# A change to a kernel

A Trainium2 kernel in Tile. Each change is traced through the code before it is run; then its result is given, and at the end why.

## The inputs

From the reference program:

~~~python
D_MODEL = 1024
BATCH = 1
SEQ = 512
DEPTH = 2
N_EVEN = (DEPTH + 1) // 2
N_ODD = DEPTH // 2
MLA_HEADS = 8
MLA_Q_RANK = 384
MLA_KV_RANK = 256
MLA_NOPE = 64
MLA_ROPE = 32
MLA_V = 64
MLA_QK = MLA_NOPE + MLA_ROPE
Q_BLOCK = 128
RET_HEADS = 8
RET_DK = 64
RET_DV = 64
RET_CHUNK = 128
RET_DECAY_BASE = 5.0
GLA_HEADS = 4
GLA_DK = 128
GLA_DV = 256
GLA_GATE_RANK = 16
GLA_TAU = 16.0
GLA_CHUNK = 64
D_FF = 2816
CONV_W = 3
ROPE_THETA = 10000.0
EPS = 1e-6
EVEN_SPLIT = (MLA_Q_RANK, MLA_KV_RANK, MLA_ROPE,
              RET_HEADS * RET_DK, RET_HEADS * RET_DK, RET_HEADS * RET_DV, RET_HEADS * RET_DV)
EVEN_IN = MLA_Q_RANK + MLA_KV_RANK + MLA_ROPE + 2 * RET_HEADS * RET_DK + 2 * RET_HEADS * RET_DV
EVEN_OUT = MLA_HEADS * MLA_V + RET_HEADS * RET_DV
ODD_SPLIT = (GLA_HEADS * GLA_DK, GLA_HEADS * GLA_DK, GLA_HEADS * GLA_DV, GLA_HEADS * GLA_DV,
             GLA_GATE_RANK, GLA_GATE_RANK)
ODD_OUT = GLA_HEADS * GLA_DV
D_MIX = D_MODEL
FOX_HEADS = 8
N_GROUPS = 4
def setup_inputs(seed=0):
    out = dict(first_inputs(seed))
    for name, value in second_inputs(seed + 1).items():
        if name != "x":
            out[name + "_2"] = value
    return out
def setup_inputs(seed=0):
    import zlib
    import numpy as np
    out = dict(_drawn_inputs(seed))
    spreads = {}
    factors = {'mla_q_norm': 8.0,
     'mla_kv_norm': 8.0,
     'mla_q_head_norm': 8.0,
     'mla_k_head_norm': 8.0,
     'ret_out_norm': 13.175,
     'gla_b_gate_fwd': 2.996,
     'gla_b_gate_bwd': 3.142,
     'gla_out_norm': 12.255,
     'ffn_conv_b': 2.75,
     's5_a_re_2': 64.0,
     's5_a_im_2': 31.928,
     's5_log_dt_2': 36.304,
     's5_b_re_2': 45.888,
     's5_b_im_2': 49.872,
     's5_c_re_2': 48.296,
     's5_c_im_2': 51.496,
     's5_b_glu_2': 200.0,
     'mlstm_conv_b_2': 48.455,
     'mlstm_i_bias_2': 64.0,
     'moe_b_group_2': 27.109,
     'moe_b_expert_2': 27.149,
     'ffn_norm': 4.205}
    for name, (base, spread) in spreads.items():
        noise = np.random.default_rng([zlib.crc32(name.encode()), seed]).standard_normal(out[name].shape)
        drawn = base * np.exp(spread * noise) if base else spread * noise
        out[name] = jnp.asarray(drawn.astype(out[name].dtype))
    for name, factor in factors.items():
        out[name] = (out[name] * factor).astype(out[name].dtype)
    return out
~~~

## The kernel

This version passes the check below. Parts that the changes do not touch are left out, as marked.

~~~python
# ... lines 1 to 5 stand in the diff
from concourse import mybir
F32 = mybir.dt.float32
F32R = mybir.dt.float32r
BF16 = mybir.dt.bfloat16
I32 = mybir.dt.int32
ACT = mybir.ActivationFunctionType
ALU = mybir.AluOpType
AX = mybir.AxisListType
PSUM = bass.MemoryType.PSUM
P = 128
S = 512
# ... lines 17 to 20 left out
class Ctx:
    def __init__(self, tc, ctx):
        self.tc, self.nc = tc, tc.nc
        nc = tc.nc
        E = ctx.enter_context
        self.gconst = self.const = E(tc.tile_pool(name="gconst", bufs=1))
        self.res = E(tc.tile_pool(name="res", bufs=8))
        self.rings = [(E(tc.tile_pool(name="wp", bufs=2)), 2, 2)]
# ... lines 29 to 31 left out
        self.ident = self.const.tile([P, P], F32, name="ident")
# ... lines 33 to 37 left out
        self.ps = E(tc.tile_pool(name="ps", bufs=1, space=PSUM))
# ... lines 39 to 41 left out
    def pool(self, stack, name, bufs, **kw):
        return stack.enter_context(self.tc.tile_pool(name=name, bufs=bufs, reuse_waits="tile", **kw))
# ... lines 44 to 59 left out
        self.const, self.small = (self.pool(self.phases, name + n, i, side="right") for n, i in (("c", 1), ("s", 2)))
# ... lines 61 to 66 left out
    def u(self, name, shape=None, dt=F32):
        return self.up.tile([P, 512], dt, tag="u", name=name, bufs=self.nu)
    def x(self, name):
        return self.res.tile([P, 512], F32, tag="x", name=name, bufs=8)
    def h(self, name):
        return self.res.tile([P, 512], F32, tag="h", name=name, bufs=4)
# ... lines 73 to 75 left out
        return self.ps.tile([P, 512], F32, tag=tag, name=tag, bufs=2)
    def mm(self):
        return self.bank("mm")
    def tr(self):
        return self.bank("tr")
    def sm(self):
        return self.bank("sm")
    def sc(self):
        return self.bank("sc")
    def load(self, src, bufs=1, eng=None):
        if isinstance(src, Packed):
            return src.ap
        self.nl += 1
        t = self.const.tile(list(src.shape), src.dtype, name=f"c{self.nl}")
        (eng or self.nc.scalar).dma_start(t, src)
        return t
# ... lines 92 to 97 left out
    def wraw(self, name):
        pool, br, _ = self.rings[-1]
        return pool.tile([P, 2048], F32, tag="wraw", name=name, bufs=br)
    def weight(self, src, n, eng=None, parts=3):
        nc = self.nc
        pool, br, bh = self.rings[self.nw % len(self.rings)]
        raw = pool.tile([P, 2048], F32, tag="wraw", name="wraw", bufs=br)
        nc.sync.dma_start(raw[:, :n], src)
        hi = pool.tile([P, 2048], F32R, tag="whi", name="whi", bufs=bh)
# ... lines 107 to 138 left out
        for _ in range(3):
# ... lines 140 to 143 left out
    def copy(self, out, in_):
        self.nc2 += 1
        if self.nc2 % 2 or not self.turns:
            self.nc.scalar.activation(out=out, in_=in_, func=ACT.Copy)
        else:
            self.nc.vector.tensor_copy(out=out, in_=in_)
# ... lines 150 to 172 left out
        ps = self.sm()
# ... lines 174 to 177 left out
        V, ps = self.nc.vector, self.colsum(acc)
        r, v, a = (self.small.tile([P, 4], F32, tag="rms" + i, name="rms" + i) for i in "rva")
        self.nc.scalar.activation(out=r, in_=ps, func=ACT.Sqrt, scale=1.0 / n, bias=self.eps(eps))
        V.tensor_scalar(out=v, in0=ps, scalar1=-0.5 / n, scalar2=-0.5 * eps, op0=ALU.mult, op1=ALU.add)
        V.reciprocal(out=r, in_=r)
        V.tensor_tensor(out=a, in0=r, in1=r, op=ALU.mult)
        V.tensor_tensor(out=a, in0=a, in1=v, op=ALU.mult)
        V.scalar_tensor_tensor(out=r, in0=a, scalar=1.5, in1=r, op0=ALU.add, op1=ALU.mult)
# ... lines 186 to 192 left out
        ps = self.tr()
        nc.tensor.matmul(ps, self.ones, d, start=True, stop=True)
# ... lines 195 to 206 left out
def weave(*parts):
    live = [[g, n, 0] for g, n in parts]
    while live:
        p = min(live, key=lambda p: p[2] / p[1])
        p[2] += 1
        try:
            next(p[0])
        except StopIteration:
            live.remove(p)
def chain(*gens):
    for g in gens:
        yield from g
def split_g(K, xT, g):
    xh, xl = [], []
    for k in range(8):
        h, l = K.ur("xh"), K.ur("xl")
        K.split_into(h, l, xT[k], g[:, k:k + 1])
        xh.append(h)
        xl.append(l)
    return xh, xl
def norm_cols(K, xT):
    acc = K.u("acc")
    for k in range(8):
        K.sumsq_add(acc, xT[k], k == 0)
    return K.rms_cols(acc, 1024, 1e-6)
def norm_split(K, xT, g):
    acc = K.u("acc")
    for k in range(7):
        K.sumsq_add(acc, xT[k], k == 0)
# ... lines 236 to 252 stand in the diff
            pg, pv = K.mm(), K.sc()
            for c, ps in ((0, pg), (1, pv)):
                for k in range(8):
                    K.mm3(ps, wh[:, k, c, :], wl[:, k, c, :], xh[k], xl[k], k == 0, k == 7)
            gt = K.u("gt")
            nc.vector.tensor_tensor(out=gt, in0=pg, in1=rb, op=ALU.mult)
            y = K.u("y")
            nc.scalar.activation(out=y, in_=gt, func=ACT.Identity, scale=cw[:, f, 1:2], bias=cb[:, f:f + 1])
            nc.vector.scalar_tensor_tensor(out=y[:, 1:512], in0=gt[:, 0:511], scalar=cw[:, f, 0:1], in1=y[:, 1:512],
                                           op0=ALU.mult, op1=ALU.add)
            nc.vector.scalar_tensor_tensor(out=y[:, 0:511], in0=gt[:, 1:512], scalar=cw[:, f, 2:3], in1=y[:, 0:511],
                                           op0=ALU.mult, op1=ALU.add)
            nc.scalar.activation(out=y, in_=y, func=ACT.Silu)
            v = K.u("v")
            nc.vector.tensor_tensor(out=v, in0=pv, in1=rb, op=ALU.mult)
            nc.vector.tensor_tensor(out=v, in0=v, in1=y, op=ALU.mult)
            h, l = (K.small.tile([P, 512], F32R, tag="hh", name=n, bufs=NH) if j < NH // 2 else K.ur(n) for n in ("hh", "hl"))
            K.split_into(h, l, v)
            hh.append(h)
            hl.append(l)
        for d in range(8):
            wh, wl = K.weight(w_down[half, d], 1408)
            wh = wh[:, :1408].rearrange("p (k n) -> p k n", k=11)
            wl = wl[:, :1408].rearrange("p (k n) -> p k n", k=11)
            ps = (K.mm, K.sc)[d % 2]()
# ... lines 278 to 283 stand in the diff
    return np.ascontiguousarray(w.reshape(2, 11, P, 8, P).transpose(0, 3, 2, 1, 4)).reshape(2, 8, P, 1408)
def lay_col(v):
    return np.ascontiguousarray(v.reshape(-1, P).T)
TWO_PI_1 = 6.28125
TWO_PI_2 = float(np.float32(2.0 * np.pi - 6.28125))
INV_2PI = float(np.float32(1.0 / (2.0 * np.pi)))
PI_IN = 3.1415925
def sincos(K, sin, cos, ang, tmp):
# ... lines 292 to 300 left out
    nc.scalar.activation(out=cos, in_=ab, func=ACT.Sin, scale=-1.0, bias=K.eps(float(np.float32(np.pi / 2)))[0:ab.shape[0]])
def rope_tables(K, pos, inv):
    nc = K.nc
    c = K.const
    p = K.load(pos)
# ... lines 306 to 320 left out
        ps = K.mm()
# ... lines 322 to 331 left out
        ps = K.mm()[:, :n]
# ... lines 333 to 337 left out
    ps = K.mm()[:n]
# ... lines 339 to 341 left out
def bc(ap, n):
    return ap.unsqueeze(2).to_broadcast([ap.shape[0], ap.shape[1], n])
def layer0(K, xT, A, late):
# ... lines 345 to 347 left out
    small = K.small
    AD, MU, SU = ALU.add, ALU.mult, ALU.subtract
    V, G = nc.vector, nc.gpsimd
# ... lines 351 to 353 left out
    V.tensor_scalar(out=go, in0=K.load(A["ret_norm"]), scalar1=0.5, scalar2=None, op0=MU)
# ... lines 355 to 362 left out
    V.tensor_copy(out=rc, in_=rc0)
# ... lines 364 to 367 left out
    def low_rank():
        for j in range(5):
            ps, = proj_T(K, A["w_c"][j] if j else w_c0, 1, 8, xh, xl)
            h, l = K.ur("ch"), K.ur("cl")
            gg = gq[:, j:j + 1] if j < 3 else gkv[:, j - 3:j - 2]
# ... lines 373 to 377 left out
        V.tensor_copy(out=krT, in_=proj_few(K, A["w_kr"], 32, xh, xl))
    low = low_rank()
    for _ in range(2):
# ... lines 381 to 419 left out
    V.tensor_scalar(out=rtab[1], in0=rtab[0], scalar1=0.125, scalar2=None, op0=MU)
    rqT, rkT, rv = ([K.u("rT") for _ in range(4)] for _ in range(3))
    for _ in chain(ret_rows(0, rqT), ret_rows(1, rkT), ret_values()):
# ... lines 423 to 427 left out
    V.tensor_scalar(out=sr, in0=y, scalar1=1.0 / 9, scalar2=1.0 / 8, op0=MU, op1=AD)
    for i in range(7, 0, -1):
        V.tensor_tensor(out=sr, in0=sr, in1=y, op=MU)
        V.tensor_scalar(out=sr, in0=sr, scalar1=1.0 / i, scalar2=None, op0=AD)
    V.tensor_tensor(out=sr, in0=sr, in1=y, op=MU)
    V.tensor_scalar(out=sr, in0=sr, scalar1=-1.0, scalar2=None, op0=MU)
    V.tensor_scalar(out=un, in0=y, scalar1=-1.0, scalar2=1.0, op0=MU, op1=AD)
    V.tensor_scalar(out=un, in0=un, scalar1=1e-19, scalar2=None, op0=ALU.max)
    nc.scalar.activation(out=lg, in_=un, func=ACT.Ln)
    V.tensor_scalar(out=msk, in0=y, scalar1=0.0625, scalar2=None, op0=ALU.is_lt)
    V.copy_predicated(lg, msk, sr)
    it = small.tile([P, 896], I32, tag="D", name="it")
    G.iota(it, pattern=[[1, 896]], base=-384, channel_multiplier=-1)
    dp, dm = c.tile([P, 896], F32, name="dp"), c.tile([P, 896], F32, name="dm")
    G.tensor_scalar(out=dp, in0=it, scalar1=0.0, scalar2=None, op0=ALU.max)
    G.tensor_scalar(out=dm, in0=it, scalar1=-1.0, scalar2=0.0, op0=MU, op1=ALU.max)
# ... lines 444 to 450 left out
    def retention():
        for pair in range(4):
            Ds = []
            for h in (2 * pair, 2 * pair + 1):
                D = small.tile([P, 896], F32, tag="D", name="D")
# ... lines 456 to 489 left out
        ps = K.colsum(acc)
        v, r2 = small.tile([P, 4], F32, tag="sv", name="sv"), small.tile([P, 4], F32, tag="sr2", name="sr2")
        o = c.tile([P, 4], F32, name="s" + nm)
        V.tensor_tensor(out=r2, in0=rc, in1=rc, op=MU)
        V.tensor_tensor(out=v, in0=ps, in1=r2, op=MU)
        V.tensor_scalar(out=v, in0=v, scalar1=1.0 / n, scalar2=1e-6, op0=MU, op1=AD)
        r = K.rsqrt(v, 4, nm)
        V.tensor_tensor(out=o, in0=r, in1=rc, op=MU)
# ... lines 498 to 501 left out
    V.tensor_tensor(out=gqk, in0=ghq[:, 0:64], in1=ghk[:, 0:64], op=MU)
    qC, qS, kC, kS = (c.tile([P, 4, 2, 16], F32, name=n) for n in ("qC", "qS", "kC", "kS"))
    for C, Sn, gh in ((qC, qS, ghq), (kC, kS, ghk)):
# ... lines 505 to 508 left out
    pr = K.sm()
# ... lines 510 to 513 left out
    V.tensor_tensor(out=k3, in0=pr[:, :128].rearrange("p (t n) -> p t n", n=32), in1=bc(rc, 32), op=MU)
    ssr = c.tile([P, 4], F32, name="ssr")
    tk = small.tile([P, 4, 32], F32, tag="tk", name="tk", bufs=1)
    V.tensor_tensor(out=tk, in0=k3, in1=k3, op=MU)
    V.tensor_reduce(out=ssr, in_=tk, axis=AX.X, op=AD)
    kr = c.tile([P, 4, 2, 16], F32, name="kr")
    ta, tb = small.tile([P, 4, 2, 16], F32, tag="ta", name="ta", bufs=1), small.tile([P, 4, 2, 16], F32, tag="tb", name="tb", bufs=1)
    V.tensor_tensor(out=ta, in0=krr, in1=kC, op=MU)
    V.tensor_tensor(out=tb, in0=krr, in1=kS, op=MU)
    V.tensor_tensor(out=kr[:, :, 0], in0=ta[:, :, 0], in1=tb[:, :, 1], op=SU)
    V.tensor_tensor(out=kr[:, :, 1], in0=ta[:, :, 1], in1=tb[:, :, 0], op=AD)
    sk2, s22 = c.tile([P, 4], F32, name="sk2"), c.tile([P, 4], F32, name="s22")
    V.tensor_tensor(out=sk2, in0=sk, in1=sk, op=MU)
    V.tensor_tensor(out=s22, in0=sq, in1=sq, op=MU)
# ... lines 528 to 541 left out
        for t, ps in proj_N(K, A["w_ukv"][b], 512, ckh, ckl):
# ... lines 543 to 550 left out
        V.tensor_tensor(out=sn, in0=sn, in1=bc(sk2, 4), op=MU)
        V.tensor_tensor(out=sn, in0=sn, in1=bc(ssr, 4), op=AD)
        nf = sn.rearrange("p t h -> p (t h)")
        V.tensor_scalar(out=nf, in0=nf, scalar1=1.0 / 96, scalar2=1e-6, op0=MU, op1=AD)
        r = K.rsqrt(nf, 16, "rk").rearrange("p (t h) -> p t h", h=4)
        V.tensor_tensor(out=r2, in0=r, in1=bc(sk, 4), op=MU)
# ... lines 557 to 563 left out
        for t, ps in proj_N(K, A["w_uq"][b], 384, cqh, cql):
# ... lines 565 to 579 left out
        V.tensor_tensor(out=scq, in0=ssq, in1=bc(s22, 4), op=MU)
        sf = scq.rearrange("p t h -> p (t h)")
        V.tensor_scalar(out=sf, in0=sf, scalar1=1.0 / 96, scalar2=1e-6, op0=MU, op1=AD)
        r = K.rsqrt(sf, 16, "scq")
        V.scalar_tensor_tensor(out=scq, in0=r.rearrange("p (t h) -> p t h", h=4), scalar=96.0 ** -0.5, in1=bc(sq, 4), op0=MU, op1=MU)
        scf[b], scn[b] = sf, c.tile([P, 16], F32, name=f"scn{b}")
        V.tensor_scalar(out=scn[b], in0=sf, scalar1=-1.0, scalar2=None, op0=MU)
    def scores(pair, t, i, den):
        h, b = 2 * pair + i, pair // 2
        ps = K.sc()
        nc.tensor.matmul(ps, qT[h][:96, t * P:(t + 1) * P], kT[h][:96, :], start=True, stop=True)
        mx = small.tile([P, 1], F32, tag="mx", name="mx", bufs=4)
        V.tensor_reduce(out=mx, in_=ps, axis=AX.X, op=ALU.max)
        i = t * 4 + h % 4
        V.tensor_scalar(out=mx, in0=mx, scalar1=scn[b][:, i:i + 1], scalar2=None, op0=MU)
# ... lines 595 to 599 left out
    for _ in attention(K, scores, lambda t: 4, vN, ah, al):
        pass
    for _ in out(0):
        pass
def attention(K, scores, blocks, vN, ah, al, result=None):
# ... lines 605 to 613 left out
        K.nc.vector.reciprocal(out=r, in_=r)
        K.nc.vector.tensor_scalar(out=pm[u][:, :n], in0=pm[u][:, :n], scalar1=r, scalar2=None, op0=ALU.mult)
# ... lines 616 to 622 left out
    def values(u):
        pair, t, _ = units[u]
        if u % 8 == 0:
            po[pair] = K.sm()
        n = blocks(t)
        for k in range(n):
            for i in range(2):
                h = 2 * pair + i
                nc.tensor.matmul(po[pair][i * 64:i * 64 + 64, t * P:(t + 1) * P], vN[k][:, h * 64:h * 64 + 64],
                                 PT[u + i][:, k * P:(k + 1) * P], start=k == 0, stop=k == n - 1)
        if u % 8 == 6:
            ah[pair], al[pair] = result(), result()
            K.split_into(ah[pair], al[pair], po[pair])
# ... lines 636 to 647 left out
        for d, ps in enumerate(proj_T(K, w[b], 4, 4, ah, al)):
# ... lines 649 to 674 left out
def layer1(K, xT, A):
    nc = K.nc
    K.phase("l1")
    c, small, V, G = K.const, K.small, nc.vector, nc.gpsimd
    AD, MU, SU = ALU.add, ALU.mult, ALU.subtract
    g = K.load(A["mix_g1"])
    go = c.tile([P, 8], F32, name="go")
    V.tensor_scalar(out=go, in0=K.load(A["gla_norm"]), scalar1=0.5, scalar2=None, op0=MU)
# ... lines 683 to 702 left out
    V.tensor_copy(out=rc, in_=rc0)
# ... lines 704 to 706 left out
    def queries_keys(h):
        qk[h] = []
        for i, ps in enumerate(proj_T(K, A["w_gqk"][h], 2, 8, xh, xl)):
            t = (K.h if i == 0 else K.u)("gqk")
            V.scalar_tensor_tensor(out=t, in0=ps, scalar=128.0 ** -0.5 if i == 0 else 1.0, in1=rb, op0=MU, op1=MU)
            qk[h].append(t)
            yield
    v = {}
    def values(h):
        v[h] = [None] * 4
        for t, ps in proj_N(K, A["w_gv"][h], 256, xh, xl):
            if t % 2 == 0:
                o = K.u("gv")
            v[h][t] = o[:, t % 2 * 256:t % 2 * 256 + 256]
            nc.scalar.activation(out=v[h][t], in_=ps, func=ACT.Copy, scale=rc[:, t:t + 1])
            yield
# ... lines 723 to 760 left out
    def decays(h, d):
# ... lines 762 to 795 left out
        for n, p in enumerate([0, 1, 2] if d == 0 else [3, 2, 1]):
            st = K.sm()
# ... lines 798 to 806 left out
    def outputs(h):
# ... lines 808 to 823 left out
        for p in range(4):
            if p % 2 == 0:
                pos.append(K.sc())
            o, cs = pos[p // 2][:, half(p)], slice(p * P, p * P + P)
# ... lines 828 to 833 left out
        s2, rv = K.u("s2"), small.tile([P, 4], F32, tag="gv", name="gv")
# ... lines 835 to 895 left out
def to_N(K, xT, h):
    for b in range(2):
        for t in range(4):
            pt = K.tr()
            for j in range(4):
                K.nc.tensor.transpose(pt[:, j * P:(j + 1) * P], xT[b * 4 + j][:, t * P:(t + 1) * P], K.ident)
            h[t][b] = (K.h, K.x)[b]("hN")
            K.copy(h[t][b], pt)
            yield
# ... lines 905 to 934 left out
def cmul(eng, o_re, o_im, a, b, t1, t2, conj=False):
    eng.tensor_tensor(out=t1, in0=a[0], in1=b[0], op=ALU.mult)
    eng.tensor_tensor(out=t2, in0=a[1], in1=b[1], op=ALU.mult)
    eng.tensor_tensor(out=o_re, in0=t1, in1=t2, op=ALU.add if conj else ALU.subtract)
    eng.tensor_tensor(out=t1, in0=a[0], in1=b[1], op=ALU.mult)
    eng.tensor_tensor(out=t2, in0=a[1], in1=b[0], op=ALU.mult)
    eng.tensor_tensor(out=o_im, in0=t1, in1=t2, op=ALU.subtract if conj else ALU.add)
def cmul_stack(eng, outs, a, b, t1, t2, conj=False):
    ops = (ALU.add, ALU.subtract) if conj else (ALU.subtract, ALU.add)
    for i in range(2):
        eng.tensor_tensor(out=t1, in0=a[0], in1=b[i], op=ALU.mult)
        eng.tensor_tensor(out=t2, in0=a[1], in1=b[1 - i], op=ALU.mult)
        for par in range(2):
            r = slice(par * 64, par * 64 + 64)
# ... lines 949 to 960 stand in the diff
    V.tensor_tensor(out=th, in0=aim, in1=dt, op=MU)
    mag, em1 = exp_acc(K, x, "mag")
# ... lines 963 to 968 stand in the diff
    V.tensor_tensor(out=PW[:, 0, 1], in0=mag, in1=cs, op=MU)
    V.tensor_tensor(out=PW[:, 1, 1], in0=mag, in1=sn, op=MU)
# ... lines 971 to 976 stand in the diff
    V.scalar_tensor_tensor(out=nr, in0=nr, scalar=-2.0, in1=t1, op0=MU, op1=AD)
    V.tensor_tensor(out=den, in0=are, in1=are, op=MU)
    V.tensor_tensor(out=t1, in0=aim, in1=aim, op=MU)
    V.tensor_tensor(out=den, in0=den, in1=t1, op=AD)
    V.reciprocal(out=den, in_=den)
# ... lines 982 to 1020 stand in the diff
        V.tensor_copy(out=bbS[par][0:64], in_=bbr[r])
        V.tensor_copy(out=bbS[par][64:128], in_=bbi[r])
# ... lines 1023 to 1047 stand in the diff
        for j in range(8):
            g = b * 8 + j
            for r in range(2):
                rr = slice(r * 64, r * 64 + 64)
                nc.tensor.matmul(ps[rr, j * 64:(j + 1) * 64], uc[g // 16][:, g % 16, :], K.ident[:, r::2], start=True, stop=True)
        o = K.u("U")
        K.copy(o, ps)
        U.append(o)
        yield
    Ug = lambda g: U[g // 8][:, (g % 8) * 64:(g % 8) * 64 + 64]
    Hs = []
    f = lambda x: x.rearrange("p a b -> p (a b)")
    for half in range(2):
        prs = slice(half * 8, half * 8 + 8)
        pv = []
        for i in range(2):
            ps = K.sc()
            for j in range(8):
                pair = half * 8 + j
                for par in range(2):
                    w = Wt[pair // 4][i]
                    nc.tensor.matmul(ps[par * 64:par * 64 + 64, j * 64:(j + 1) * 64],
                                     w[:, (pair % 4) * P + par * 64:(pair % 4) * P + par * 64 + 64], Ug(2 * pair + par),
                                     start=True, stop=True)
            pv.append(ps)
            yield
        er, ei = f(Er[:, prs]), f(Ei[:, prs])
        vr, vi, t1, t2 = K.u("vr"), K.u("vi"), K.u("vt1"), K.u("vt2")
        cmul(V, vr, vi, (er, ei), (pv[0], pv[1]), t1, t2, conj=True)
        r0 = f(R0[half])
# ... lines 1078 to 1082 left out
        for h in hs:
            V.memset(h3(h)[:, :, 0:1], 0.0)
        s = slice(0, 63)
        cmul_stack(V, [h3(h)[:, :, 1:64] for h in hs], (h3(er)[:, :, s], h3(ei)[:, :, s]), (h3(gr)[:, :, s], h3(gi)[:, :, s]),
# ... lines 1087 to 1142 stand in the diff
        for q in range(2):
            ps = K.mm()
            for g4 in range(4):
                for half in range(2):
                    g = b * 16 + half * 8 + q * 4 + g4
                    pair, par = g // 2, g % 2
                    o = ps[half * 64:half * 64 + 64, g4 * P:(g4 + 1) * P]
                    nc.tensor.matmul(o, Ug(g), T[g // 8][:, g % 8, :], start=True, stop=False)
                    nc.tensor.matmul(o, Hs[pair // 8][par][:, (pair % 8) * 64:(pair % 8) * 64 + 64],
                                     CP[pair // 4][par][:, (pair % 4) * P:(pair % 4) * P + P], start=False, stop=True)
            for tt in range(2):
                K.copy(Ys[tt].rearrange("p (t g c) -> p t g c", t=4, g=8)[:, :, q * 4:q * 4 + 4, :],
                       ps.rearrange("p (g t c) -> p t g c", g=4, t=8)[:, tt * 4:tt * 4 + 4])
            yield
        for tt in range(2):
            pt = K.tr()
            for i in range(4):
                nc.tensor.transpose(pt[:, i * P:(i + 1) * P], Ys[tt][:, i * P:(i + 1) * P], K.ident)
            for half in range(2):
                nc.scalar.activation(out=yT[2 * b + half].rearrange("p (n t) -> p t n", t=8)[:, tt * 4:tt * 4 + 4],
# ... lines 1163 to 1202 left out
def ln_stats(K, z):
    nc, small = K.nc, K.small
    V = nc.vector
    st = small.tile([P, 2, 6], F32, tag="lnst", name="lnst")
# ... lines 1207 to 1209 left out
    V.bn_aggr(out=mv, in_=st)
# ... lines 1211 to 1226 left out
        nc.vector.tensor_tensor(out=z[i], in0=z[i], in1=g[i], op=ALU.mult)
        (last or nc.gpsimd).tensor_tensor(out=z[i], in0=z[i], in1=b[i], op=ALU.add)
def load_rows(K, src, tiles=None):
    o = tiles or [K.u("lnr") for _ in range(2)]
# ... lines 1231 to 1237 stand in the diff
    AD, MU = ALU.add, ALU.mult
    idb = c.tile([P, P], BF16, name="idb")
    V.tensor_copy(out=idb, in_=K.ident)
    cm = c.tile([P, P], BF16, name="cm")
    V.memset(cm, 0.0)
    G.affine_select(out=cm, in_=cm, pattern=[[-1, P]], compare_op=ALU.is_ge, fill=NEG, base=0, channel_multiplier=1)
    idr = c.tile([8, 8], F32R, name="idr")
    V.tensor_copy(out=idr, in_=K.ident[:8, :8])
    xh, xl = [], []
    for k in range(8):
        h_, l_ = K.ur("xh"), K.ur("xl")
        K.split_into(h_, l_, xT[k])
        xh.append(h_)
        xl.append(l_)
    uc = [k4(K, "uc").rearrange("p (g n) -> p g n", g=16) for _ in range(2)]
    qT, kT, vN = [], [], []
    cTh, cTl = (c.tile([8, 512], F32R, name=n) for n in ("cTh", "cTl"))
    def inputs():
        xa = [[x_.rearrange("p (m a) -> p a m", a=4) for x_ in xs] for xs in (xh, xl)]
        for b in range(2):
            wh, wl = (w.rearrange("p (k n) -> p k n", k=8) for w in K.weight(A["w_u"][b], 2048))
            for a in range(4):
                ps = K.mm()[:, :256]
                for k in range(8):
                    K.mm3(ps, xa[0][k][:, a], xa[1][k][:, a], wh[:, k, :], wl[:, k, :], k == 0, k == 7)
                K.copy(uc[b][:, :, a * 16:(a + 1) * 16], ps.rearrange("p (g c) -> p g c", c=16))
                yield
    def queries_keys():
        for o, w in ((qT, "w_fq"), (kT, "w_fk")):
            for b in range(2):
                for ps in proj_T(K, A[w][b], 2, 8, xh, xl):
                    t = K.u("fqk")
                    K.copy(t, ps)
                    o.append(t)
                    yield
    def forget():
        ls, z = log_forget(K, proj_few(K, A["w_f"], 8, xh, xl)[:8], K.load(A["fox_fb"])[:8], 8)
        V.tensor_tensor_scan(out=z, data0=z, data1=ls, initial=0.0, op0=AD, op1=AD)
        V.tensor_scalar(out=z, in0=z, scalar1=-8.0, scalar2=None, op0=MU)
        K.split_into(cTh, cTl, z)
        yield
    def values():
        for b in range(2):
            for t, ps in proj_N(K, A["w_fv"][b], 256, xh, xl):
                if b == 0:
                    vN.append(K.x("fv"))
                K.copy(vN[t][:, b * 256:(b + 1) * 256], ps)
                yield
    ah, al = [None] * 8, [None] * 8
    yT = []
# ... lines 1288 to 1307 left out
    def glu():
        bgl = c.tile([P, 4], F32, name="bgl")
        V.tensor_scalar(out=bgl, in0=K.load(A["b_glu"]), scalar1=0.5, scalar2=None, op0=MU)
        yh, yl = [], []
        for k in range(4):
            h_, l_ = K.ur("yh"), K.ur("yl")
            K.split_into(h_, l_, yT[k])
            yh.append(h_)
            yl.append(l_)
        for b in range(2):
            for i, ps in enumerate(proj_T(K, A["w_glu"][b], 2, 4, yh, yl)):
# ... lines 1319 to 1321 left out
                V.scalar_tensor_tensor(out=z, in0=z, scalar=1.0, in1=yT[j], op0=AD, op1=MU)
                ah[4 + j], al[4 + j] = K.ur("ah"), K.ur("al")
                K.split_into(ah[4 + j], al[4 + j], z, 0.5)
# ... lines 1325 to 1332 stand in the diff
        if not spare:
            t = k4(K, "ah", F32R)
            spare.extend((t[:, 512:], t[:, :512]))
        return spare.pop()
    weave((attention(K, scores, lambda t: t + 1, vN, ah, al, result), 37),
          (chain(outputs, glu(), out_proj(K, hN, w_out[1], ah, al, 4)), 30))
    ws = [K.weight(w, 2048) for w in w_out[0]]
    g, b = ([t[:, :512], t[:, 512:]] for t in (k4(K, "g"), k4(K, "b")))
    expert_pools(K, "m0", 7)
    for x, src in ((g, gb[0]), (b, gb[1])):
        load_rows(K, src, x)
    parts, choose, R = route()
    out_proj_ln(K, hN, ws, ah, al, 0, g, b, *parts)
    choose()
    return R
def prep2(z):
    w = z["even_w_in_2"][0]
    ph = lambda a: np.ascontiguousarray(a.reshape(16, 2, 64, -1).transpose(1, 2, 0, 3)).reshape(P, -1)
    rep = np.ascontiguousarray(np.broadcast_to(z["s5_log_dt_2"][0][:, None], (32, 64)))
    return dict(
# ... lines 1353 to 1356 left out
        s5_br=ph(z["s5_b_re_2"][0]), s5_bi=ph(z["s5_b_im_2"][0]),
        s5_cr=ph(z["s5_c_re_2"][0].transpose(0, 2, 1)), s5_ci=ph(z["s5_c_im_2"][0].transpose(0, 2, 1)),
        s5_d=np.ascontiguousarray(z["s5_d_2"][0].T), w_glu=lay_T(z["s5_w_glu_2"][0], 2), b_glu=lay_col(z["s5_b_glu_2"][0]))
NE = 16
BIG = 1.0e30
OOB = 8192.0
CAP = 128
NR = 4
def expert_pools(K, name, units):
    K.span(name, units, keep=True)
    K.ring(name, 2, 3)
def router(K, hN, A, D, tag):
    nc, c, small = K.nc, K.const, K.small
    V, G = nc.vector, nc.gpsimd
# ... lines 1371 to 1382 left out
    wr, br, ws = c.tile([P, 8, 20], F32, name=tag + "wg"), c.tile([P, 20], F32, name=tag + "bg"), c.tile([P, 20], F32, name=tag + "ws")
# ... lines 1384 to 1392 left out
    def tile(t):
        hT = []
        for i in range(2):
            pt = K.tr()
            for j in range(4):
                nc.tensor.transpose(pt[:, j * P:(j + 1) * P], hN[t][i][:, j * P:(j + 1) * P], K.ident)
            hT.append(K.u("hT"))
            K.copy(hT[i], pt)
        o = state[t] = K.sm()[:, :20]
        for k in range(8):
            nc.tensor.matmul(o, hT[k // 4][:, k % 4 * P:k % 4 * P + P], wr[:, k], start=k == 0, stop=k == 7)
# ... lines 1404 to 1412 left out
    R = dict(rank=keep("rank", [P, 8]), rhs=keep("rhs", [P, 8, 2, 16], BF16), idx=keep("idx", [P, 16], I32), row=keep("row", [P, 8], I32), eb=keep("eb", [P, 8]),
# ... lines 1414 to 1417 left out
    def first_max(x, mx, oh, m):
        wide = lambda a: a.to_broadcast(list(x.shape))
# ... lines 1420 to 1424 left out
    def choose():
# ... lines 1426 to 1434 left out
        E = c.tile([P, 2, 4, 16], F32, name=tag + "E")
# ... lines 1436 to 1498 left out
def experts(K, hN, A, D, R, rows, tag):
    nc, tc, small = K.nc, K.tc, K.small
    V, G = nc.vector, nc.gpsimd
    idx = R["idx"]
    def load(e, i):
        eng = G if (i == 2 or e < 2) and e < NE - 1 else V
        return K.weight(A[tag + ("_w_gate", "_w_up", "_w_down")[i]][e], 2048, eng, 4 if e < 4 else 1 if e < NE - 1 else 2)
    gb = [load_rows(K, r, [K.x("lnr") for _ in range(2)]) for r in rows]
# ... lines 1507 to 1557 left out
    for e in range(NE + 1):
        if e < NE:
            W = [load(e, i) for i in range(3)]
# ... lines 1561 to 1648 left out
def prep_moe(z, l):
    wr = np.concatenate([z["moe_w_group_2"][l], z["moe_w_expert_2"][l].transpose(1, 0, 2).reshape(1024, 16)], 1)
    return dict(
        wr=lay_N(wr, 1)[0], br=rows(np.concatenate([z["moe_b_group_2"][l], z["moe_b_expert_2"][l].reshape(-1)])),
        w_gate=np.stack([lay_N(w, 1)[0] for w in z["moe_w_gate_2"][l]]), w_up=np.stack([lay_N(w, 1)[0] for w in z["moe_w_up_2"][l]]),
        w_down=np.stack([lay_N(w, 1)[0] for w in z["moe_w_down_2"][l]]))
def prep_const():
    ar = lambda n: np.arange(n, dtype=np.float32)
    return dict(iota=rows(ar(P)), pcol=ar(P).reshape(P, 1), tokb=rows(np.tile(ar(4) * P - OOB, 2)), eb=rows(ar(NE) * P))
def layer3(K, hN, A, w_out, gb, tokens, expert_pools, route):
    nc = K.nc
    V, G = nc.vector, nc.gpsimd
# ... lines 1661 to 1667 left out
    def values(c):
        ws = [[w.rearrange("p (k n) -> p k n", k=8) for w in K.weight(A["w_mv"][2 * c + i], 2048)] for i in range(2)]
        for t in range(4):
            s = slice(t * P, (t + 1) * P)
            for i, (wh, wl) in enumerate(ws):
                ps = (K.mm, K.sc)[i]()[:, :256]
                for k in range(8):
                    K.mm3(ps, xh[k][:, s], xl[k][:, s], wh[:, k, :], wl[:, k, :], k == 0, k == 7)
                h = 4 * c + 2 * i
                nc.scalar.activation(out=v[:, t, h:h + 2, 0:128], in_=ps.rearrange("p (h d) -> p h d", d=P), func=ACT.Copy)
            yield
# ... lines 1679 to 1697 left out
    def gates():
        ps, ib = proj_few(K, A["w_if"], 40, xh, xl), K.load(A["if_b"])
        ls, z = log_forget(K, ps[32:40], ib[32:40], 8)
        m, st = K.u("mM")[:8], K.u("mst")[:40]
# ... lines 1702 to 1714 left out
    def queries_keys(h):
        for j, ps in enumerate(proj_T(K, A["w_mqk"][h], 2, 8, xh, xl)):
            i = 8 * j + h
            y = K.u("mqk")
            nc.scalar.activation(out=y, in_=ps, func=ACT.Identity, scale=cw[:, i, 3:4], bias=cb[:, i:i + 1])
            for d in range(1, 4):
                V.scalar_tensor_tensor(out=y[:, d:], in0=ps[:, :512 - d], scalar=cw[:, i, 3 - d:4 - d], in1=y[:, d:], op0=MU, op1=AD)
            K.silu2(y)
            qk.append(y)
            yield
# ... lines 1725 to 1731 left out
    def head(h):
# ... lines 1733 to 1741 left out
        W = [K.u("W") for _ in range(3)]
        Ws = [W[0], W[1][:, :384], W[2][:, :256], W[1][:, 384:]]
# ... lines 1744 to 1800 left out
def prep3(z):
# ... lines 1802 to 1805 left out
    return dict(
# ... lines 1807 to 1810 left out
PACKS = (
    (("mix_g", 8), ("q_norm", 3), ("kv_norm", 2), ("inv", 48), ("q_head", 96), ("k_head", 96), ("theta", 16), ("ret_norm", 4)),
    (("f0_g", 8), ("f0_cw", 66), ("f0_cb", 22), ("mix_g1", 8), ("gla_norm", 8), ("b_gate", 8), ("f1_g", 8), ("f1_cw", 66),
     ("f1_cb", 22), ("fox_fb", 1), ("s5_are", 16), ("s5_aim", 16), ("s5_ldt", 16), ("b_glu", 4), ("m0_wr", 160), ("m0_br", 20),
# ... lines 1815 to 1817 left out
def unpack(K, A, i):
    n = A[f"pk{i}"].shape[1]
    t = K.gconst.tile([P, n], F32, name=f"pk{i}")
# ... lines 1821 to 1824 left out
        o += w
def program(tc, A, out):
    nc = tc.nc
# ... lines 1828 to 1834 stand in the diff
        K.span("a", 42)
        layer0(K, xT, A, lambda: unpack(K, A, 1))
        K.start_turns(1, 0)
        ffn(K, xT, A["f0_up"], A["f0_cw"], A["f0_cb"], A["f0_down"], A["f0_g"], "f0")
# ... lines 1839 to 1849 stand in the diff
        Xs, gb = experts(K, hN, A, D, R, lns[3], "m1")
        for t in combine(K, hN, D, R, Xs, gb):
            for i in range(2):
                nc.sync.dma_start(out[t * P:(t + 1) * P, i * 512:(i + 1) * 512], hN[t][i])
        K.close()
def prep(z):
    z = {n: np.asarray(a) for n, a in z.items()}
    a = dict(xT=np.ascontiguousarray(z["x"][0].T.reshape(8, P, 512).transpose(1, 0, 2)))
    a.update(prep0(z))
    a.update(prep1(z))
    a.update(prep2(z))
    a.update(prep3(z))
    a.update(prep_const())
    for l in range(2):
# ... lines 1864 to 1869 left out
        for n, v in prep_moe(z, l).items():
            a[f"m{l}_{n}"] = v
# ... lines 1872 to 1891 left out
~~~

## The check

Each version is built for the chip and then run in the instruction-level simulator with its race detector on. The run must end, and the outputs must be finite and agree with the reference within bounds. A version can fail by a data race, a semaphore race, a deadlock, NaN or inf, wrong values, a read of memory that it has not written, or a refusal by the build. The simulator fills memory that was never written with NaN and refuses most reads of bytes that still belong to an earlier tile. Tile gives a tile its slot at its first write; tiles of one tag take their slots in the order in which the code first writes them, while other ready work may be reordered; a deadlock over slots is found when the kernel is built.

## Change 1, to the kernel above

~~~diff
--- before.py
+++ after.py
@@ -1,5 +1,4 @@
 from contextlib import ExitStack
-from itertools import islice
 import numpy as np
 import concourse.bass as bass
 import concourse.tile as tile
@@ -236,17 +235,19 @@
     xs = split_g(K, xT, g)
     K.sumsq_add(acc, xT[7], False)
     return *xs, K.rms_cols(acc, 1024, 1e-6)
-def ffn(K, xT, w_up, conv_w, conv_b, w_down, norm_g, tag):
+def ffn(K, xT, w_up, conv_w, conv_b, w_down, norm_g, tag, beside=None):
     nc = K.nc
     K.phase(tag)
     g, cb = K.load(norm_g), K.load(conv_b)
     cw = K.load(conv_w).rearrange("p (f c) -> p f c", c=3)
     xh, xl, rc = norm_split(K, xT, g)
     rb = K.row_bcast(rc, "rb")
+    beside = beside() if beside else iter(())
     for half in range(2):
         hh, hl = [], []
         for j in range(11):
             f = half * 11 + j
+            next(beside, None)
             wh, wl = K.weight(w_up[f], 2048, nc.gpsimd if f < 2 else None)
             wh = wh.rearrange("p (k c n) -> p k c n", k=8, c=2)
             wl = wl.rearrange("p (k c n) -> p k c n", k=8, c=2)
@@ -278,6 +279,8 @@
             for k in range(11):
                 K.mm3(ps, wh[:, k, :], wl[:, k, :], hh[k], hl[k], k == 0, k == 10)
             nc.vector.tensor_tensor(out=xT[d], in0=xT[d], in1=ps, op=ALU.add)
+    for _ in beside:
+        pass
 def lay_up(w):
     return np.ascontiguousarray(w.reshape(8, P, 2, 22, P).transpose(3, 1, 0, 2, 4)).reshape(22, P, 2048)
 def lay_down(w):
@@ -949,12 +952,18 @@
             eng.tensor_tensor(out=outs[par][i * 64:i * 64 + 64], in0=t1[r], in1=t2[r], op=ops[i])
 def k4(K, name, dt=F32):
     return K.const.tile([P, 1024], dt, tag="k4", name=name, bufs=6)
-def s5_states(K, A, uc, S):
+def s5_params(K, A, D):
     nc = K.nc
     V, G, c, small = nc.vector, nc.gpsimd, K.const, K.small
     AD, MU, SU = ALU.add, ALU.mult, ALU.subtract
     are, aim, ldt = K.load(A["s5_are"]), K.load(A["s5_aim"]), K.load(A["s5_ldt"])
     t = lambda n, dt=F32: small.tile([P, 16], dt, tag="sv" + n, name=n, bufs=1)
+    work = lambda n: small.tile([P, 512], F32, tag="sw", name=n, bufs=6)
+    two = lambda x: (x[:, :256], x[:, 256:])
+    v3 = lambda a: a.rearrange("p (a b) -> p a b", b=16)
+    (br, bi), (cr, cn) = two(K.h("br")), two(K.h("cr"))
+    for o, n in ((br, "s5_br"), (bi, "s5_bi"), (cr, "s5_cr"), (cn, "s5_ci")):
+        nc.scalar.dma_start(o, A[n])
     dt, _ = exp_acc(K, ldt, "dt")
     x, th, t1, t2 = t("x"), t("th"), t("t1"), t("t2")
     V.tensor_tensor(out=x, in0=are, in1=dt, op=MU)
@@ -963,6 +972,12 @@
     sn, cs, hs = t("sn"), t("cs"), t("hs")
     sincos(K, sn, cs, th, (t("ki", I32), t("kf"), t("ab")))
     nc.scalar.activation(out=hs, in_=th, func=ACT.Sin, scale=0.5)
+    zero = work("zero")
+    G.memset(zero, 0.0)
+    for quad in range(4):
+        for i in range(2):
+            nc.sync.dma_start(D["t"][quad, :, 4 * i:4 * i + 4], zero.rearrange("p (a b) -> p a b", b=P))
+    yield
     PW = c.tile([P, 2, 9, 16], F32, name="PW")
     V.memset(PW[:, 0, 0], 1.0)
     V.memset(PW[:, 1, 0], 0.0)
@@ -971,6 +986,7 @@
     l1 = (PW[:, 0, 1], PW[:, 1, 1])
     for j in range(2, 9):
         cmul(V, PW[:, 0, j], PW[:, 1, j], l1, (PW[:, 0, j - 1], PW[:, 1, j - 1]), t1, t2)
+    yield
     nr, zr, zi, den = t("nr"), t("zr"), t("zi"), t("den")
     V.tensor_tensor(out=nr, in0=hs, in1=hs, op=MU)
     V.tensor_tensor(out=t1, in0=em1, in1=cs, op=MU)
@@ -982,39 +998,37 @@
     cmul(V, zr, zi, (are, aim), (nr, l1[1]), t1, t2, conj=True)
     V.tensor_tensor(out=zr, in0=zr, in1=den, op=MU)
     V.tensor_tensor(out=zi, in0=zi, in1=den, op=MU)
-    m8, ph = t("m8"), c.tile([P, 2, 16], F32, name="ph")
+    m8, ph = K.m8, (t("ph0"), t("ph1"))
     V.tensor_tensor(out=m8, in0=mag, in1=mag, op=MU)
     V.tensor_tensor(out=m8, in0=m8, in1=m8, op=MU)
     V.tensor_tensor(out=m8, in0=m8, in1=m8, op=MU)
     pr, pi = cs, sn
     for i in range(3):
-        nr_, ni_ = (ph[:, 0], ph[:, 1]) if i == 2 else (t(f"pr{i}"), t(f"pi{i}"))
+        nr_, ni_ = ph if i == 2 else (t(f"pr{i}"), t(f"pi{i}"))
         V.tensor_tensor(out=t1, in0=pr, in1=pr, op=MU)
         V.tensor_tensor(out=t2, in0=pi, in1=pi, op=MU)
         V.tensor_tensor(out=nr_, in0=t1, in1=t2, op=SU)
         V.scalar_tensor_tensor(out=ni_, in0=pr, scalar=2.0, in1=pi, op0=MU, op1=MU)
         pr, pi = nr_, ni_
-    Er, Ei = (k4(K, n).rearrange("p (a b) -> p a b", a=16) for n in ("Er", "Ei"))
-    T1, T2 = K.u("e1").rearrange("p (a b) -> p a b", a=16), K.u("e2").rearrange("p (a b) -> p a b", a=16)
-    V.tensor_copy(out=Er[:, :, 0], in_=ph[:, 0])
-    V.tensor_copy(out=Ei[:, :, 0], in_=ph[:, 1])
-    L = 1
-    while L < 64:
-        b = tuple(E[:, :, L - 1:L].to_broadcast([P, 16, L]) for E in (Er, Ei))
-        cmul(V, Er[:, :, L:2 * L], Ei[:, :, L:2 * L], (Er[:, :, 0:L], Ei[:, :, 0:L]), b, T1[:, :, :L], T2[:, :, :L])
-        L *= 2
-    R0 = [K.u("R0").rearrange("p (a b) -> p a b", b=64) for _ in range(2)]
-    for i in range(2):
-        V.tensor_copy(out=R0[i], in_=bc(m8[:, i * 8:i * 8 + 8], 64))
-        V.memset(R0[i][:, :, 0:1], 0.0)
-    br, bi = K.u("br")[:, :256], K.u("bi")[:, :256]
-    nc.scalar.dma_start(br, A["s5_br"])
-    nc.scalar.dma_start(bi, A["s5_bi"])
-    v3 = lambda a: a.rearrange("p (a b) -> p a b", b=16)
-    bb, bs = K.u("bb"), K.u("bs")
+    yield
+    T1, T2 = (x.rearrange("p (a b) -> p a b", a=8) for x in two(work("et")))
+    for hf in range(2):
+        prs = slice(hf * 8, hf * 8 + 8)
+        Er, Ei = (work(n).rearrange("p (a b) -> p a b", a=8) for n in ("Er", "Ei"))
+        V.tensor_copy(out=Er[:, :, 0], in_=ph[0][:, prs])
+        V.tensor_copy(out=Ei[:, :, 0], in_=ph[1][:, prs])
+        L = 1
+        while L < 64:
+            b = tuple(E[:, :, L - 1:L].to_broadcast([P, 8, L]) for E in (Er, Ei))
+            cmul(V, Er[:, :, L:2 * L], Ei[:, :, L:2 * L], (Er[:, :, 0:L], Ei[:, :, 0:L]), b, T1[:, :, :L], T2[:, :, :L])
+            L *= 2
+        for n, E in (("er", Er), ("ei", Ei)):
+            nc.sync.dma_start(D[n][:, prs], E)
+        yield
+    bb, bs = K.h("bb"), K.h("bs")
     bbr, bbi = v3(bb[:, 0:256]), v3(bb[:, 256:512])
     bbS = [v3(bs[:, i * 256:i * 256 + 256]) for i in range(2)]
-    s1, s2 = K.u("s1")[:, :256], K.u("s2")[:, :256]
+    s1, s2 = two(work("s1"))
     cmul(V, bbr, bbi, (bc(zr, 16), bc(zi, 16)), (v3(br), v3(bi)), v3(s1), v3(s2))
     for par in range(2):
         r = slice(par * 64, par * 64 + 64)
@@ -1023,25 +1037,67 @@
     yield
     wide = lambda a: a.to_broadcast([P, 4, 8, 16])
     PWv = PW.rearrange("p i s a -> p i a s")
-    Wt = []
-    Ws = []
+    x4 = lambda w: w.rearrange("p (a s c) -> p a s c", a=4, s=8)
     for quad in range(4):
         prs = slice(quad * 4, quad * 4 + 4)
-        Ws.append([K.u("Wr"), K.u("Wi")])
-        x4 = lambda w: w.rearrange("p (a s c) -> p a s c", a=4, s=8)
+        Ws = [work("Wr"), work("Wi")]
         pw = tuple(wide(PWv[:, i, prs, 7::-1].unsqueeze(3)) for i in range(2))
-        cmul(V, *(x4(w) for w in Ws[quad]), pw, tuple(wide(b[:, prs].unsqueeze(2)) for b in (bbr, bbi)), x4(K.u("a1")), x4(K.u("a2")))
+        cmul((G, V)[quad % 2], *(x4(w) for w in Ws), pw, tuple(wide(b[:, prs].unsqueeze(2)) for b in (bbr, bbi)), x4(work("a1")), x4(work("a2")))
         yield
-    for quad in range(4):
-        out = []
-        for w in Ws[quad]:
+        for i, w in enumerate(Ws):
             pt = K.sm()
             for j in range(4):
                 nc.tensor.transpose(pt[:, j * P:(j + 1) * P], w[:, j * P:(j + 1) * P], K.ident)
-            o = K.u("Wt")
+            o = work("Wt")
             K.copy(o, pt)
-            out.append(o)
-        Wt.append(out)
+            nc.sync.dma_start(D["wt"][quad, :, i], o)
+    V.tensor_scalar(out=cn, in0=cn, scalar1=-1.0, scalar2=None, op0=MU)
+    cs_ = K.h("cs")
+    cS = [v3(cs_[:, i * 256:i * 256 + 256]) for i in range(2)]
+    for par in range(2):
+        r = slice(par * 64, par * 64 + 64)
+        V.tensor_copy(out=cS[par][0:64], in_=v3(cr)[r])
+        V.tensor_copy(out=cS[par][64:128], in_=v3(cn)[r])
+    dcol = K.load(A["s5_d"])
+    dg = small.tile([16, 8, 16], F32, tag="dg", name="dg", bufs=1)
+    for quad in range(4):
+        prs = slice(quad * 4, quad * 4 + 4)
+        CP = [work("CP0"), work("CP1")]
+        pw = tuple(wide(PWv[:, i, prs, 1:9].unsqueeze(3)) for i in range(2))
+        cmul_stack((G, V)[quad % 2], [x4(w) for w in CP], pw, tuple(wide(v3(b)[:, prs].unsqueeze(2)) for b in (cr, cn)), x4(work("a1")), x4(work("a2")),
+                   conj=True)
+        for par in range(2):
+            nc.sync.dma_start(D["cp"][quad, :, par], CP[par])
+        yield
+        Kc = small.tile([16, 8, P], F32, tag="Kc", name="Kc", bufs=1)
+        for par in range(2):
+            ps = K.sm()
+            for pair in range(4):
+                pg = quad * 4 + pair
+                o = ps[0:16, pair * P:(pair + 1) * P]
+                nc.tensor.matmul(o[:, 0:16], bbS[par][:, pg], cS[par][:, pg], start=True, stop=True)
+                nc.tensor.matmul(o[:, 16:128], bbS[par][:, pg], CP[par][:, pair * P:pair * P + 112], start=True, stop=True)
+            K.copy(Kc[:, par::2, :], ps[0:16, :].rearrange("p (a b) -> p a b", b=P))
+        V.tensor_tensor(out=dg, in0=K.ident[0:16, 0:16].unsqueeze(1).to_broadcast([16, 8, 16]), in1=bc(dcol[:, quad * 8:quad * 8 + 8], 16), op=MU)
+        V.tensor_tensor(out=Kc[:, :, 0:16], in0=Kc[:, :, 0:16], in1=dg, op=AD)
+        for s in range(8):
+            nc.sync.dma_start(D["t"][quad, s * 16:s * 16 + 16, :, s * 16:P], Kc[:, :, 0:P - s * 16])
+        yield
+def s5_states(K, D, uc, S):
+    nc = K.nc
+    V = nc.vector
+    Wt = []
+    for quad in range(4):
+        Wt.append([K.u("Wt"), K.u("Wt")])
+        for i in range(2):
+            nc.sync.dma_start(Wt[quad][i], D["wt"][quad, :, i])
+    Er, Ei = (k4(K, n).rearrange("p (a b) -> p a b", a=16) for n in ("Er", "Ei"))
+    nc.sync.dma_start(Er, D["er"])
+    nc.sync.dma_start(Ei, D["ei"])
+    R0 = [K.u("R0").rearrange("p (a b) -> p a b", b=64) for _ in range(2)]
+    for i in range(2):
+        V.tensor_copy(out=R0[i], in_=bc(K.m8[:, i * 8:i * 8 + 8], 64))
+        V.memset(R0[i][:, :, 0:1], 0.0)
     U = []
     for b in range(4):
         ps = K.sc()
@@ -1087,56 +1143,17 @@
                    h3(t1)[:, :, s], h3(t2)[:, :, s])
         Hs.append(hs)
         yield
-    S.update(PW=PW, bbS=bbS, Ug=Ug, Hs=Hs)
-def s5_outputs(K, A, S, yT):
+    S.update(Ug=Ug, Hs=Hs)
+def s5_outputs(K, D, S, yT):
     nc = K.nc
-    V, G, c, small = nc.vector, nc.gpsimd, K.const, K.small
-    AD, MU = ALU.add, ALU.mult
-    PW, bbS, Ug, Hs = (S[n] for n in ("PW", "bbS", "Ug", "Hs"))
-    v3 = lambda a: a.rearrange("p (a b) -> p a b", b=16)
-    x4 = lambda w: w.rearrange("p (a s c) -> p a s c", a=4, s=8)
-    wide = lambda a: a.to_broadcast([P, 4, 8, 16])
-    PWv = PW.rearrange("p i s a -> p i a s")
-    cr, cn = K.u("cr")[:, :256], K.u("cn")[:, :256]
-    nc.scalar.dma_start(cr, A["s5_cr"])
-    nc.scalar.dma_start(cn, A["s5_ci"])
-    V.tensor_scalar(out=cn, in0=cn, scalar1=-1.0, scalar2=None, op0=MU)
-    cs_ = K.u("cs")
-    cS = [v3(cs_[:, i * 256:i * 256 + 256]) for i in range(2)]
-    for par in range(2):
-        r = slice(par * 64, par * 64 + 64)
-        V.tensor_copy(out=cS[par][0:64], in_=v3(cr)[r])
-        V.tensor_copy(out=cS[par][64:128], in_=v3(cn)[r])
-    CP = []
+    Ug, Hs = S["Ug"], S["Hs"]
+    CP, T = [], []
     for quad in range(4):
-        prs = slice(quad * 4, quad * 4 + 4)
-        C = [K.u("CP0"), K.u("CP1")]
-        pw = tuple(wide(PWv[:, i, prs, 1:9].unsqueeze(3)) for i in range(2))
-        cmul_stack((G, V)[quad % 2], [x4(w) for w in C], pw, tuple(wide(v3(b)[:, prs].unsqueeze(2)) for b in (cr, cn)), x4(K.u("a1")), x4(K.u("a2")),
-                   conj=True)
-        CP.append(C)
-        yield
-    dcol = K.load(A["s5_d"])
-    T = []
-    for quad in range(4):
+        CP.append([K.u("CP0"), K.u("CP1")])
+        for par in range(2):
+            nc.sync.dma_start(CP[quad][par], D["cp"][quad, :, par])
         T.append(k4(K, "T").rearrange("p (g n) -> p g n", g=8))
-        G.memset(T[quad], 0.0)
-        Kc = small.tile([16, 8, P], F32, tag="Kc", name="Kc", bufs=2)
-        for par in range(2):
-            ps = K.mm()
-            for pair in range(4):
-                pg = quad * 4 + pair
-                o = ps[0:16, pair * P:(pair + 1) * P]
-                nc.tensor.matmul(o[:, 0:16], bbS[par][:, pg], cS[par][:, pg], start=True, stop=True)
-                nc.tensor.matmul(o[:, 16:128], bbS[par][:, pg], CP[quad][par][:, pair * P:pair * P + 112], start=True, stop=True)
-            K.copy(Kc[:, par::2, :], ps[0:16, :].rearrange("p (a b) -> p a b", b=P))
-        for g in range(8):
-            gg = quad * 8 + g
-            V.scalar_tensor_tensor(out=Kc[:, g, 0:16], in0=K.ident[0:16, 0:16], scalar=dcol[:, gg:gg + 1], in1=Kc[:, g, 0:16],
-                                   op0=MU, op1=AD)
-        for s in range(8):
-            nc.sync.dma_start(T[quad][s * 16:s * 16 + 16, :, s * 16:P], Kc[:, :, 0:P - s * 16])
-        yield
+        nc.sync.dma_start(T[quad], D["t"][quad])
     for b in range(2):
         yT += [K.u("yT") for _ in range(2)]
         Ys = [K.u("Ys0"), K.u("Ys1")]
@@ -1231,7 +1248,7 @@
     for i, t in enumerate(o):
         K.nc.scalar.dma_start(t, src[i * 512:(i + 1) * 512].unsqueeze(0).to_broadcast([P, 512]))
     return o
-def layer2(K, xT, A, w_out, gb, hN, expert_pools, route):
+def layer2(K, xT, A, D, w_out, gb, hN, expert_pools, route):
     nc = K.nc
     K.phase("x0")
     V, G, c, small = nc.vector, nc.gpsimd, K.const, K.small
@@ -1325,8 +1342,10 @@
                 yield
     st = {}
     K.turns = False
-    outputs = s5_outputs(K, A, st, yT)
-    weave((chain(s5_states(K, A, uc, st), islice(outputs, 8)), 22), (chain(inputs(), forget(), to_N(K, xT, hN), values(), queries_keys()), 33))
+    outputs = s5_outputs(K, D, st, yT)
+    for _ in inputs():
+        pass
+    weave((s5_states(K, D, uc, st), 11), (chain(forget(), to_N(K, xT, hN), values(), queries_keys()), 25))
     K.turns = True
     spare = []
     def result():
@@ -1828,7 +1847,9 @@
     with ExitStack() as ctx:
         K = Ctx(tc, ctx)
         dram = ctx.enter_context(tc.tile_pool(name="dram", bufs=1, space=bass.MemoryType.DRAM))
-        D = dict(x=dram.tile([512, 1024], F32, name="dx"), y=dram.tile([NE * P, 1024], F32, name="dy"))
+        D = dict(x=dram.tile([512, 1024], F32, name="dx"), y=dram.tile([NE * P, 1024], F32, name="dy"),
+                 er=dram.tile([P, 16, 64], F32, name="der"), ei=dram.tile([P, 16, 64], F32, name="dei"), wt=dram.tile([4, P, 2, 512], F32, name="dwt"),
+                 cp=dram.tile([4, P, 2, 512], F32, name="dcp"), t=dram.tile([4, P, 8, P], F32, name="dt"))
         A = dict(A)
         unpack(K, A, 0)
         xT = [K.x("xT") for _ in range(8)]
@@ -1839,11 +1860,12 @@
         K.start_turns(0, 0)
         layer1(K, xT, A)
         K.start_turns(1, 0)
-        ffn(K, xT, A["f1_up"], A["f1_cw"], A["f1_cb"], A["f1_down"], A["f1_g"], "f1")
+        K.m8 = K.gconst.tile([P, 16], F32, name="m8")
+        ffn(K, xT, A["f1_up"], A["f1_cw"], A["f1_cb"], A["f1_down"], A["f1_g"], "f1", lambda: s5_params(K, A, D))
         hN = [[None, None] for _ in range(4)]
         lns = [(A["ln_g"][i], A["ln_b"][i]) for i in range(4)]
         K.start_turns(0, 1)
-        R = layer2(K, xT, A, A["x0_out"], lns[0], hN, expert_pools, lambda: router(K, hN, A, D, "m0"))
+        R = layer2(K, xT, A, D, A["x0_out"], lns[0], hN, expert_pools, lambda: router(K, hN, A, D, "m0"))
         Xs, gb = experts(K, hN, A, D, R, lns[1], "m0")
         tokens = combine(K, hN, D, R, Xs, gb)
         R = layer3(K, hN, A, A["x1_out"], lns[2], tokens, expert_pools, lambda: router(K, hN, A, D, "m1"))
~~~

### Trace

1. Hunks in order.
 - The `islice` import goes.
 - `ffn` gains `beside`, a generator stepped once per `j` (22 times) and drained at the end.
 - `s5_states` splits. `s5_params` runs inside the f1 `ffn` on `small` (tag `sw`, 6 slots of 2 KiB; `Kc`, `dg`, `sv*`), res tag `h` (4 slots), const `PW` and PSUM tag `sm`. It writes DRAM tiles `er`, `ei`, `wt`, `cp`, `t`.
 - The new `s5_states` and `s5_outputs` load those back.
 - `layer2` takes `D`, runs `inputs()` first, and weaves 11 against 25.
 - `program` adds five DRAM tiles and `K.m8` in `gconst`.

2. Does the generator finish, and in the right phase? `beside = beside() if beside else iter(())` follows `K.phase(tag)`, and the body first runs at `next(beside, None)`, so `K.const` and `K.small` are f1's. Yields: zero 1, PW 1, ph 1, halves 2, bb 1, W 4, then CP and Kc 8, giving 18. There are 22 calls, so it ends inside the loops. The f0 call passes nothing and gets an empty iterator.

3. Tag `sw`, six slots, by first write. `zero` is written by `G.memset`. In half 0, `Er` and `Ei` are copied into, then `et` is written by `cmul`; half 1 adds `Er` and `Ei`. That makes six. `s1` is seventh and needs any earlier tile freed, such as `zero`, whose readers are the eight zero DMAs issued earlier. Quad 0 of W first writes a1, a2, Wr, Wi, then Wt twice, again six. The a1 of quad 1 needs any earlier tile freed, and all their readers (transposes, DMAs) stand before it in the code. CP takes four per quad: quad 1's a1 and a2 use two slots, and its CP0 and CP1 can use quad 0's a1 and a2, dead after `cmul_stack`. No tile waits for a reader that the code places after it, so no slot cycle arises.

4. Tag `h`, four slots, but five tiles: `br`, `cr`, `bb`, `bs`, `cs`. Is the fifth blocked? `bi` is the other half of `br`, and both are last read by `cmul(V, bbr, bbi, ...)`. `cs` is first written afterwards by `V.tensor_copy(out=cS[par][0:64], ...)`, so it takes `br`'s slot. `cr` and `cn` stay live to the last `cmul_stack`, and `bb` to quad 3 of W. Layer1's `gqk` tiles precede, and `to_N`'s four `hN` tiles follow the end of `s5_params`. Nothing else printed takes `h` in `ffn`.

5. Half tables. `two(work("et"))` gives 256 columns, viewed [P,8,32]; L runs 1,2,4,8,16,32, so `T1[:, :, :L]` reaches exactly 32. `Er` is [P,8,64], filled 0..63. `D["er"][:, prs]` is [P,8,64]; halves 0:8 and 8:16 cover all 16 before `nc.sync.dma_start(Er, D["er"])`. `ph[0][:, prs]` is [P,8], matching `Er[:, :, 0]`.

6. Is all of `D["t"]` written before it is read? Zero DMAs: 4 quads by 2 blocks of [P,4,128] cover [P,8,P]. Then rows s*16..s*16+15, columns s*16..127 come from `Kc[:, :, 0:P - s * 16]`; s=0 gives 128 columns, s=7 gives 16. These overwrite zeros, so write order matters: both are issued from `nc.sync`, and the Trainium skill's DMA page says same-queue DMAs are not ordered and a completion semaphore is needed. The DRAM tiles come from `tc.tile_pool(... DRAM)`, whose write-after-write and read-after-write dependencies Tile tracks and guards with semaphores. `T[quad]` then reads [P,8,P] complete. `wt` (4×2) and `cp` (4×2) are covered likewise.

7. The diagonal term. Old: `ident * dcol[:, gg] + Kc[:, g, 0:16]`. New: `dg` = ident broadcast [16,8,16] times `bc(dcol[:, quad*8:...], 16)` [16,8,16]. `dcol` is [16,32], so dg[c,g,c'] = I[c,c']·d[c,g], the same value. Both inputs start at partition 0. `Kc` has one slot; quad 1's copy waits for quad 0's eight DMAs.

8. Engines. `cmul((G, V)[quad % 2], ...)` on GpSimd takes `PWv`, `bbr`, `bbi` and `work` tiles, all SBUF, so the rule that GpSimd cannot reach PSUM is respected. The reversed `7::-1` slice is now read by GpSimd on quads 0 and 2; its step is a signed element step, and the Trainium skill does not say it is barred. `cmul_stack` on GpSimd is unchanged in form; its cross-partition writes are tracked by Tile.

9. PSUM. `K.sm()` replaces `K.mm()` for `Kc`. `ffn` loops take `mm` and `sc`; `colsum` took `sm` earlier. Each Kc matmul is a lone start/stop group on disjoint columns, so clearing bits harms no open sum. PE writes the bank, one `K.copy` reads it, and the tag's two banks rotate.

10. `K.m8` is made in `gconst` before the f1 `ffn`, written by three multiplies in `s5_params`, and read in `s5_states` for `R0`. `gconst` is not a phase pool, so it survives. `PW`, `bbS` and `cS` need not survive, and `S.update(Ug=Ug, Hs=Hs)` drops `PW` and `bbS` consistently.

11. Slots in x0. `k4`, six slots: uc 2, Er, Ei, T×4, then `ah`, the old order. T[2] and T[3] need two of uc, Er and Ei, whose readers end in `s5_states`, woven to its end before `outputs` starts. `outputs` allocates all T in its first step, before attention reaches its first `result()` (u = 6). Tag `u`: the old code held Ws 8 beside Wt 8, plus bb, bs and later CP 8 while xh/xl (16) and fqk lived. The new code holds Wt 8, R0 2, U 4, vr..vt2 and Hs 4; CP comes after the weave, when xh/xl are dead. Demand falls.

12. Is `uc` complete before use? `for _ in inputs(): pass` precedes the weave, so the U matmuls follow all its copies. `s5_states` yields 4 + 6 and the other chain 1+8+8+8 = 25; the weights only pace.

13. Names dropped from `s5_states` (`AD`, `MU`, `c`, `small`): printed remaining lines use `V`, `nc`, `bc`, `ALU`. Lines 1078 to 1082, `exp_acc`, `K.eps` and the pool sizing are left out and settle nothing. Space in f1 grows by about 12 KiB `sw`, 4 KiB `Kc` and small pieces; the total cannot be formed.

14. Forecast. No printed line yields a cycle, an unwritten read or a changed value. The riskiest new access is the read `nc.sync.dma_start(T[quad], D["t"][quad])` after overlapping zero and Kc writes; allocation of `t` through the DRAM tile pool closes it. What remains is unseen space in f1. A pass is expected.

Verdict before the run: it passes the check (chance of passing: 75 in 100).

### Result

The version passed the check. It also gave the right result on a Trainium2 chip.

## Why change 1 passed

A near version deadlocked:

~~~text
DeadlockException: Deadlock detected!
Tile hN_12023 (needed by I-12024, InstActivation from kernel.py::146) is waiting for a slot of tag 'x' of pool 'res' (bufs=8); all of that tag's slots are held by fv_11702, fv_11729, fv_11775, fv_11802, xT_89, xT_90, xT_91, xT_92.
Tile tr_12058 (needed by I-12059, InstMatmult from kernel.py::904) is waiting for a slot of tag 'tr' (without tag= or offset=, a tile's tag is its name) of pool 'ps' (bufs=2); all of that tag's slots are held by tr_12018, tr_12051.
[cut]
~~~

From that version to this one:

~~~diff
--- before.py
+++ after.py
@@ -1346,5 +1346,5 @@
     for _ in inputs():
         pass
-    weave((s5_states(K, D, uc, st), 11), (chain(forget(), values(), to_N(K, xT, hN), queries_keys()), 25))
+    weave((s5_states(K, D, uc, st), 11), (chain(forget(), to_N(K, xT, hN), values(), queries_keys()), 25))
     K.turns = True
     spare = []
~~~

The riskiest place is tag `x`, with `bufs=8` in `res`. On entry to `layer2` the eight `xT` tiles hold all eight slots. Two later users need four slots each: `vN.append(K.x("fv"))`, and `to_N`, whose `b = 1` pass writes `(K.h, K.x)[b]("hN")`. Sixteen tiles pass through eight slots.

The line that keeps this right is `chain(forget(), to_N(K, xT, hN), values(), queries_keys())`. In `to_N` the `b = 0` pass reads `xT[0..3]` and writes `h` tiles. Those four `x` slots then come free for the four `hN` tiles of `b = 1`. That pass reads `xT[4..7]`, whose slots then go to `fv`.

The near version puts `values()` first. Tiles of one tag are first written in code order, so the four `fv` tiles take the freed slots. The message shows it: `hN_12023` waits on `x`, held by four `fv` and `xT_89` to `xT_92`, likely `xT[4..7]`. Those are released only after the last `b = 1` transposes. These need a `tr` bank, and both (`tr_12018`, `tr_12051`) are held, likely awaiting the copies into `hN`. That is a cycle.

The slot-order rule is from the check's statement; the cycle is from the message and code. The old kernel also had `to_N` before `values()` in its own `chain`.

The trace in hindsight. The forecast was right, but the deciding place was passed over. Step 4 worked the `h` tag and step 11 `k4` and `u`; tag `x` was not counted. Step 12 listed the chain and closed with "the weights only pace", without testing the order inside it.

Two details above are false, and neither changes the forecast. Step 11 calls the `k4` order "the old order", but the old `weave` stepped `s5_states` first, which wrote `Er` and `Ei` before `inputs()` wrote `uc`. Step 13 lists `ALU` among the names used, but no printed line of the new `s5_states` uses it.

Steps 3, 4, 6 and 11 closed real slot and ordering risks. Step 13 left open the f1 space total and the unprinted `exp_acc`, `K.eps` and pool sizes; the passing build, run and chip result settle that they fit and work for these inputs. The demand claim for tag `u` in step 11 leaned partly on left-out lines, such as the definition of `K.ur`.

To carry over. When a change regroups generators in a `chain` or `weave`, count each pool tag they share and check that the one whose reads release the old tiles comes before the one that takes the freed slots.
